# A change to a kernel

A Trainium2 kernel in Tile. Each change is traced through the code before it is run; then its result is given, and at the end why.

## The inputs

From the reference program:

~~~python
D_MODEL = 1024
BATCH = 1
SEQ = 512
DEPTH = 1
MEM_LEN = 256
N_BRANCH = 3
MIX_W = D_MODEL // 2
CONV_K = 3
SB_HEADS = 8
SB_HEAD_DIM = MIX_W // SB_HEADS
SB_BLOCK = 128
RET_HEADS = 4
RET_HEAD_DIM = MIX_W // RET_HEADS
RET_CHUNK = 128
XA_HEADS = 4
XA_HEAD_DIM = D_MODEL // XA_HEADS
D_FF = 4 * D_MODEL
ROPE_BASE = 10000.0
EPS = 1e-6
SPLIT_POINTS = tuple(MIX_W * i for i in range(1, 11))
IN_COLS = 10 * MIX_W + N_BRANCH * D_MODEL
kernel_name = "hybrid_gated_conv_stickbreak_retention_block"
_drawn_inputs = setup_inputs
def setup_inputs(seed: int = 0) -> dict:
    key = jax.random.key(seed)
    ks = jax.random.split(key, 20)
    f32 = jnp.float32
    def nrm(k, shape, scale):
        return jax.random.normal(k, shape, f32) * scale
    return {
        "x": nrm(ks[0], (BATCH, SEQ, D_MODEL), 1.0),
        "mem": nrm(ks[1], (BATCH, MEM_LEN, D_MODEL), 1.0),
        "norm_mix_g": 1.0 + nrm(ks[2], (DEPTH, D_MODEL), 0.02),
        "w_in": nrm(ks[3], (DEPTH, D_MODEL, IN_COLS), D_MODEL ** -0.5),
        "b_gate": nrm(ks[4], (DEPTH, N_BRANCH, D_MODEL), 0.02),
        "conv_w": nrm(ks[5], (DEPTH, CONV_K, MIX_W), CONV_K ** -0.5),
        "conv_b": nrm(ks[6], (DEPTH, MIX_W), 0.02),
        "ret_norm_g": 1.0 + nrm(ks[7], (DEPTH, MIX_W), 0.02),
        "w_branch": nrm(ks[8], (DEPTH, N_BRANCH, MIX_W, D_MODEL), MIX_W ** -0.5),
        "w_o": nrm(ks[9], (DEPTH, D_MODEL, D_MODEL), D_MODEL ** -0.5),
        "norm_xa_g": 1.0 + nrm(ks[10], (DEPTH, D_MODEL), 0.02),
        "norm_mem_g": 1.0 + nrm(ks[11], (DEPTH, D_MODEL), 0.02),
        "w_xq": nrm(ks[12], (DEPTH, D_MODEL, D_MODEL), D_MODEL ** -0.5),
        "w_xkv": nrm(ks[13], (DEPTH, D_MODEL, 2 * D_MODEL), D_MODEL ** -0.5),
        "w_xo": nrm(ks[14], (DEPTH, D_MODEL, D_MODEL), D_MODEL ** -0.5),
        "norm_mlp_g": 1.0 + nrm(ks[15], (DEPTH, D_MODEL), 0.02),
        "w_up": nrm(ks[16], (DEPTH, D_MODEL, D_FF), D_MODEL ** -0.5),
        "w_down": nrm(ks[17], (DEPTH, D_FF, D_MODEL), D_FF ** -0.5),
        "final_g": 1.0 + nrm(ks[18], (D_MODEL,), 0.02),
    }
def setup_inputs(seed=0):
    import zlib
    import numpy as np
    out = dict(_drawn_inputs(seed))
    spreads = {}
    factors = {'b_gate': 8.0,
     'conv_b': 5.815,
     'ret_norm_g': 8.0,
     'norm_xa_g': 8.0,
     'norm_mem_g': 8.0,
     'norm_mlp_g': 9.959,
     'final_g': 8.51}
    for name, (base, spread) in spreads.items():
        noise = np.random.default_rng([zlib.crc32(name.encode()), seed]).standard_normal(out[name].shape)
        drawn = base * np.exp(spread * noise) if base else spread * noise
        out[name] = __import__('jax').numpy.asarray(drawn.astype(out[name].dtype))
    for name, factor in factors.items():
        out[name] = (out[name] * factor).astype(out[name].dtype)
    return out
~~~

## The kernel

This version passes the check below.

~~~python
from contextlib import ExitStack
import numpy as np
import concourse.bass as bass
import concourse.tile as tile
from concourse import mybir
from concourse.masks import make_identity
from concourse._compat import with_exitstack
F32 = mybir.dt.float32
F32R = mybir.dt.float32r
AF = mybir.ActivationFunctionType
ALU = mybir.AluOpType
P = 128
T = 512
D = 1024
KT = D // P
NT = T // P
MEM = 256
W = 512
SBH, SBD = 8, 64
RH, RD = 4, 128
XH, XD = 4, 256
FF = 4096
EPS = 1e-6
CW = 1024
C_BG, C_CW, C_CB, C_RG = 0, 24, 36, 40
C_N = 44
UNITS, SCRS = 31, 12
RAWS, WBUFS, AHEAD = 3, 5, 1
@with_exitstack
def trunk_kernel(ctx: ExitStack, tc: tile.TileContext, x, mem, par, rot, dqd, kdec, g_mix, g_xa, g_mem, g_mlp,
                 g_fin, w_in, w_br, w_o, w_xq, w_xk, w_xv, w_xo, w_up, w_down, out):
    nc = tc.nc
    te, act, dve, pool = nc.tensor, nc.scalar, nc.vector, nc.gpsimd
    const = ctx.enter_context(tc.tile_pool(name="const", bufs=1))
    wpool = ctx.enter_context(tc.tile_pool(name="wpool", bufs=1))
    upool = ctx.enter_context(tc.tile_pool(name="upool", bufs=1))
    spool = ctx.enter_context(tc.tile_pool(name="spool", bufs=1))
    small = ctx.enter_context(tc.tile_pool(name="small", bufs=4))
    psum = ctx.enter_context(tc.tile_pool(name="psum", bufs=4, space=bass.MemoryType.PSUM))
    def unit(name, shape=(P, 2, 512), dt=F32R):
        return upool.tile(list(shape), dt, name=name, tag="u", bufs=UNITS)
    def scr(name, shape=(P, 512), dt=F32):
        return spool.tile(list(shape), dt, name=name, tag="s", bufs=SCRS)
    def mmps(name="mm"):
        return psum.tile([P, 512], F32, name=name, tag="mm", bufs=4)
    def atps(name="at"):
        return psum.tile([P, 512], F32, name=name, tag="at", bufs=4)
    class Split:
        def __init__(self, name, n, cols=512):
            self.per = 1024 // cols
            self.n, self.cols = n, cols
            self.h = [unit(name + "_h", (P, self.per, cols)) for _ in range(n // self.per)]
            self.l = [unit(name + "_l", (P, self.per, cols)) for _ in range(n // self.per)]
        def __call__(self, k):
            return self.h[k // self.per][:, k % self.per, :], self.l[k // self.per][:, k % self.per, :]
        def span(self, k, n, sl):
            assert k % self.per + n <= self.per
            u, o = k // self.per, k % self.per
            return self.h[u][:, o:o + n, sl], self.l[u][:, o:o + n, sl]
    ident = const.tile([P, P], F32, name="ident")
    make_identity(nc, ident)
    half = const.tile([P, 4], F32, name="half")
    pool.memset(half, -0.5)
    ones = const.tile([P, 512], F32, name="ones")
    pool.memset(ones, 1.0)
    prm = const.tile([P, C_N], F32, name="prm")
    kdt = const.tile([P, RH], F32, name="kdt")
    def load_g(g, eng=None):
        g_bc = unit("g_bc", (P, D), F32)
        (eng or act).dma_start(out=g_bc, in_=g.rearrange("(o d) -> o d", o=1).broadcast_to([P, D]))
        return g_bc
    def load_x():
        xs = [unit("x", (P, D), F32) for _ in range(NT)]
        for t in range(NT):
            act.dma_start(out=xs[t], in_=x[t * P:(t + 1) * P, :])
        return xs
    class Stream:
        def __init__(self, keys):
            self.keys = keys
            self.raw, self.parts = {}, {}
            self.nd = self.ns = 0
        def load(self, n):
            while self.nd < min(n, len(self.keys)):
                raw = wpool.tile([P, CW], F32, name="w_raw", bufs=RAWS)
                t, c = self.keys[self.nd]
                nc.sync.dma_start(out=raw, in_=t[c])
                self.raw[self.nd] = raw
                self.nd += 1
        def pump(self, i, ahead):
            while self.ns < min(len(self.keys), i + ahead):
                self.load(self.ns + RAWS)
                raw = self.raw.pop(self.ns)
                wh = wpool.tile([P, CW], F32R, name="w_hi", bufs=WBUFS)
                wl = wpool.tile([P, CW], F32R, name="w_lo", bufs=WBUFS)
                act.copy(out=wh, in_=raw)
                dve.tensor_tensor(out=wl, in0=raw, in1=wh.bitcast(F32), op=ALU.subtract)
                self.parts[self.ns] = (wh, wl)
                self.ns += 1
    plan = []
    def item(fn, *chunks):
        plan.append((chunks, fn))
    def capture(build):
        n = len(plan)
        build()
        got = plan[n:]
        del plan[n:]
        return got
    def run_plan():
        keys, index = [], {}
        for chunks, _ in plan:
            for t, c in chunks:
                k = (t.tensor.name, c)
                if k not in index:
                    index[k] = len(keys)
                    keys.append((t, c))
        st = S["stream"] = Stream(keys)
        done = 0
        for chunks, fn in plan:
            if chunks:
                ids = [index[(t.tensor.name, c)] for t, c in chunks]
                new = max(done, max(ids) + 1)
                st.pump(new, AHEAD)
                done = new
                fn(*[st.parts[i] for i in ids])
            else:
                fn()
        plan.clear()
    def split(hi, lo, src):
        act.copy(out=hi, in_=src)
        dve.tensor_tensor(out=lo, in0=src, in1=hi.bitcast(F32), op=ALU.subtract)
    def split_scaled(hi, lo, src, s):
        act.activation(out=hi, in_=src, func=AF.Copy, scale=s)
        dve.scalar_tensor_tensor(out=lo, in0=src, scalar=s, in1=hi.bitcast(F32),
                                 op0=ALU.mult, op1=ALU.subtract)
    def mm3(ps, lh, ll, rh, rl, first, last):
        te.matmul(ps, lh, rh, start=first, stop=False)
        te.matmul(ps, lh, rl, start=False, stop=False)
        te.matmul(ps, ll, rh, start=False, stop=last)
    def wv(w, a):
        return [t.rearrange("p (a b) -> p a b", a=a) for t in w]
    def proj_t(ps, w, a, sl=slice(None), nk=8, c0=0):
        wh, wl = wv(w, nk)
        for k in range(nk):
            ah, al = a(k)
            mm3(ps, wh[:, k, c0:c0 + P], wl[:, k, c0:c0 + P], ah[:, sl], al[:, sl], k == 0, k == nk - 1)
    def proj_m(ps, ws, a, t, k0, nk):
        for i, w in enumerate(ws):
            wh, wl = wv(w, 2)
            for j in range(2):
                k = k0 + 2 * i + j
                ah, al = a(k)
                sl = slice(t * P, (t + 1) * P)
                mm3(ps, ah[:, sl], al[:, sl], wh[:, j, :], wl[:, j, :], k == 0, k == nk - 1)
    def items_m(src, c0, a, done, nt=NT, tok_outer=False):
        chunks = [(src, c0 + i) for i in range(4)]
        if tok_outer:
            pss = {}
            for t in range(nt):
                def mm(*ws, t=t):
                    pss[t] = mmps()
                    proj_m(pss[t], ws, a(), t, 0, 8)
                item(mm, *chunks)
                item(lambda t=t: done(t, pss[t]))
        else:
            pss = []
            for i in range(4):
                def fn(w, i=i):
                    if i == 0:
                        pss.extend(mmps() for _ in range(nt))
                    for t in range(nt):
                        proj_m(pss[t], [w], a(), t, 2 * i, 8)
                        if i == 3:
                            done(t, pss[t])
                item(fn, chunks[i])
    def rstd_of(ms, n):
        r = small.tile([P, n], F32, name="rstd")
        pool.tensor_tensor(out=r, in0=ms, in1=half[:, :n], op=ALU.pow)
        return r
    def sumsq(src, c, ss, dst):
        cs = slice(c * 512, (c + 1) * 512)
        act.activation(out=dst[:, cs], in_=src[:, cs], func=AF.Square, accum_out=ss[:, c:c + 1])
    def norm_rstd(ss):
        ms = small.tile([P, 1], F32, name="ms")
        dve.tensor_tensor(out=ms, in0=ss[:, 0:1], in1=ss[:, 1:2], op=ALU.add)
        dve.tensor_scalar(out=ms, in0=ms, scalar1=1.0 / D, scalar2=EPS, op0=ALU.mult, op1=ALU.add)
        return rstd_of(ms, 1)
    def norm_begin(key, src):
        S["xn", key] = unit("xn", (P, D), F32)
        S["ss", key] = small.tile([P, 2], F32, name="ss", bufs=6)
        sumsq(src, 0, S["ss", key], S["xn", key])
    def norm_end(key, src, g_bc):
        xn, ss = S["xn", key], S.pop(("ss", key))
        sumsq(src, 1, ss, xn)
        r = norm_rstd(ss)
        dve.scalar_tensor_tensor(out=xn, in0=src, scalar=r, in1=g_bc, op0=ALU.mult, op1=ALU.mult)
    def norm_T(key, dst, t):
        xn = S.pop(("xn", key))
        for g in range(2):
            ps = atps()
            for k in range(4):
                c = g * 4 + k
                te.transpose(ps[:, k * P:(k + 1) * P], xn[:, c * P:(c + 1) * P], ident)
            pv = ps.rearrange("p (a b) -> p a b", a=4)
            for o in range(0, 4, dst.per):
                hi, lo = dst.span(g * 4 + o, dst.per, slice(t * P, (t + 1) * P))
                split(hi, lo, pv[:, o:o + dst.per, :])
    S = {}
    def first_loads():
        xs = S["xs"] = [unit("x", (P, D), F32) for _ in range(NT)]
        ld = lambda t: nc.sync.dma_start(out=xs[t], in_=x[t * P:(t + 1) * P, :])
        st = S["stream"]
        ld(0)
        S["g"] = load_g(g_mix, nc.sync)
        act.preload_act_table_set("natural_log_exp_and_others")
        st.load(2)
        ld(1)
        st.load(3)
        ld(2)
        ld(3)
        act.dma_start(out=prm, in_=par)
        act.dma_start(out=kdt, in_=kdec)
        S["hT"] = Split("hT", KT)
    def norm_x0(t):
        norm_begin(t, S["xs"][t])
        norm_end(t, S["xs"][t], S["g"])
    hT = lambda: S["hT"]
    item(first_loads)
    item(lambda: norm_x0(0))
    item(lambda: norm_T(0, S["hT"], 0))
    def item_t(fn, src, c, a=hT, sl=slice(None)):
        def go(w):
            ps = mmps()
            proj_t(ps[:, sl], w, a(), sl)
            fn(ps)
        item(go, (src, c))
    sec = lambda i: 4 * i
    def sv_alloc():
        S["v"] = [unit("sb_v", (P, 2, 4, 2 * SBD)) for _ in range(4)]
    def sv_done(t, ps):
        for i in range(2):
            dst = S["v"][2 * i + t // 2][:, t % 2]
            split(dst[:, :, 0:SBD], dst[:, :, SBD:2 * SBD],
                  ps[:, i * 256:(i + 1) * 256].rearrange("p (a d) -> p a d", a=4))
    item(sv_alloc)
    sv = capture(lambda: items_m(w_in, sec(5), hT, sv_done, tok_outer=True))
    for t in range(NT):
        plan.append(sv[2 * t])
        if t < NT - 1:
            item(lambda t=t: norm_x0(t + 1))
        plan.append(sv[2 * t + 1])
        if t < NT - 1:
            item(lambda t=t: norm_T(t + 1, S["hT"], t + 1))
    def sq_done(m):
        def fn(ps):
            q = S["sq", m] = unit("sb_q")
            split_scaled(q[:, 0, :], q[:, 1, :], ps, SBD ** -0.5)
        return fn
    def sk_done(m):
        def fn(ps):
            k = S["sk", m] = unit("sb_k")
            split(k[:, 0, :], k[:, 1, :], ps)
        return fn
    def diag(ap):
        pool.affine_select(out=ap, in_=ap, pattern=[[-1, P]], base=0, channel_multiplier=1,
                           compare_op=ALU.is_gt, fill=0.0)
    def sb_scores(hd, tb):
        hp, e = divmod(hd, 2)
        q, k = S["sq", hp], S["sk", hp]
        rows = slice(64 * e, 64 * e + 64)
        s = (tb + 1) * P
        tsl = slice(tb * P, s)
        z = atps("z")
        mm3(z[:, :s], q[rows, 0, tsl], q[rows, 1, tsl], k[rows, 0, :s], k[rows, 1, :s], True, True)
        e1 = scr("sb_e")
        act.activation(out=e1[:, :s], in_=z[:, :s], func=AF.Abs)
        act.activation(out=e1[:, :s], in_=e1[:, :s], func=AF.Exp, scale=-1.0)
        act.activation(out=e1[:, :s], in_=e1[:, :s], func=AF.Ln, bias=1.0)
        dve.scalar_tensor_tensor(out=e1[:, :s], in0=z[:, :s], scalar=0.0, in1=e1[:, :s],
                                 op0=ALU.max, op1=ALU.add)
        diag(e1[:, tsl])
        suf = scr("sb_suf")
        dve.tensor_tensor_scan(out=suf[:, :s][:, ::-1], data0=ones[:, :s], data1=e1[:, :s][:, ::-1],
                               initial=0.0, op0=ALU.mult, op1=ALU.add)
        dve.tensor_tensor(out=suf[:, :s], in0=z[:, :s], in1=suf[:, :s], op=ALU.subtract)
        act.activation(out=suf[:, :s], in_=suf[:, :s], func=AF.Exp)
        diag(suf[:, tsl])
        S["a", hd, tb] = suf
    def sb_transpose(hd, tb):
        a = S.pop(("a", hd, tb))
        n = tb + 1
        aps = atps("aT")
        for sb in range(n):
            te.transpose(aps[:, sb * P:(sb + 1) * P], a[:, sb * P:(sb + 1) * P], ident)
        src = aps[:, :n * P].rearrange("p (a b) -> p a b", b=P)
        if tb == 0:
            S["aT", hd, 0] = unit("sb_a0", (P, 2, 4, P))
        if tb == 2:
            S["aT", hd, 1] = [unit("sb_a1", (P, 8, P)) for _ in range(2)]
        if tb < 2:
            u = S["aT", hd, 0]
            hi, lo = u[:, 0], u[:, 1]
            o = tb
        else:
            hi, lo = S["aT", hd, 1]
            o = 3 * (tb - 2)
        split(hi[:, o:o + n, :], lo[:, o:o + n, :], src)
    def sb_out(hd, tp):
        if tp == 0:
            S["o", hd] = atps("o")
        o = S["o", hd]
        hl = S.pop(("aT", hd, tp))
        hl = [hl[:, 0], hl[:, 1]] if tp == 0 else hl
        ostart = [0, 1] if tp == 0 else [0, 3]
        nblk = 1 if tp == 0 else 3
        for sb in range(nblk + 1):
            vv = S["v"][2 * (hd // 4) + sb // 2][:, sb % 2, hd % 4, :]
            for i in range(2):
                if sb < nblk:
                    step = ostart[1] - ostart[0]
                    rhs = hl[i][:, sb:sb + step + 1:step, :]
                    dst = o[:, 2 * tp * P:(2 * tp + 2) * P]
                else:
                    rhs = hl[i][:, ostart[1] + sb, :]
                    dst = o[:, (2 * tp + 1) * P:(2 * tp + 2) * P]
                te.matmul(dst, vv, rhs, start=sb == 0 and i == 0, stop=sb == nblk and i == 1,
                          skip_group_check=True)
        if tp == 1:
            hp, e = divmod(hd, 2)
            rows = slice(64 * e, 64 * e + 64)
            if e == 0:
                S["op", hp] = scr("sb_o")
            op = S["op", hp]
            act.copy(out=op[rows, :], in_=o[64:128, :])
            dve.tensor_tensor(out=op[rows, :], in0=o[0:64, :], in1=op[rows, :], op=ALU.add)
            if e == 1:
                u = S["sb", hp] = unit("sb_out")
                split(u[:, 0, :], u[:, 1, :], op)
                del S["op", hp]
            del S["o", hd]
    def branch(name):
        return lambda: (lambda k: (S[name, k][:, 0, :], S[name, k][:, 1, :]))
    def cc_done(m):
        def fn(ps):
            S["cc"] = scr("cv_c")
            act.copy(out=S["cc"], in_=ps)
        return fn
    def ch_done(m):
        def fn(ps):
            u = S["cu"] = scr("cv_u", (P, 514))
            pool.memset(u[:, 0:2], 0.0)
            dve.tensor_tensor(out=u[:, 2:514], in0=ps, in1=S["cc"], op=ALU.mult)
        return fn
    def cb_done(m):
        def fn(ps):
            u, cv = S["cu"], S["cc"]
            w_ = lambda i: prm[:, C_CW + i * 4 + m:C_CW + i * 4 + m + 1]
            dve.tensor_scalar(out=cv, in0=u[:, 0:512], scalar1=w_(0),
                              scalar2=prm[:, C_CB + m:C_CB + m + 1], op0=ALU.mult, op1=ALU.add)
            for i in (1, 2):
                dve.scalar_tensor_tensor(out=cv, in0=u[:, i:i + 512], scalar=w_(i), in1=cv,
                                         op0=ALU.mult, op1=ALU.add)
            dve.tensor_tensor(out=cv, in0=ps, in1=cv, op=ALU.mult)
            o = S["cv", m] = unit("cv_out")
            split(o[:, 0, :], o[:, 1, :], cv)
        return fn
    def ret_tables():
        S["rot"] = unit("rot", (P, 2, 512), F32)
        S["dqd"] = unit("dqd", (P, 2, RH, P), F32)
        act.dma_start(out=S["rot"], in_=rot)
        act.dma_start(out=S["dqd"], in_=dqd)
        S["rv"] = [unit("r_v", (P, 2, 512), F32) for _ in range(2)]
    def rv_done(t, ps):
        act.copy(out=S["rv"][t // 2][:, t % 2, :], in_=ps)
    def rot_done(h, i):
        def fn(ps):
            if i == 0:
                S["rqk", h] = unit("r_qk", (P, 2, 512), F32)
            dst = S["rqk", h][:, i, :]
            sw = scr("r_sw")
            act.copy(out=sw[0:64, :], in_=ps[64:128, :])
            act.copy(out=sw[64:128, :], in_=ps[0:64, :])
            pool.tensor_tensor(out=sw, in0=sw, in1=S["rot"][:, 1, :], op=ALU.mult)
            dve.tensor_tensor(out=dst, in0=ps, in1=S["rot"][:, 0, :], op=ALU.mult)
            dve.tensor_tensor(out=dst, in0=dst, in1=sw, op=ALU.add)
        return fn
    def t_item(fn, s, m):
        item_t(fn, w_in, sec(s) + m)
    t_item(sq_done(0), 3, 0)
    t_item(sk_done(0), 4, 0)
    def sqk(m):
        t_item(sq_done(m), 3, m)
        t_item(sk_done(m), 4, m)
    def conv(m):
        t_item(cc_done(m), 1, m)
        t_item(ch_done(m), 2, m)
        t_item(cb_done(m), 0, m)
    def rqk(h):
        t_item(rot_done(h, 0), 6, h)
        t_item(rot_done(h, 1), 7, h)
    def fillers():
        sqk(1), conv(0), conv(1), conv(2), sqk(2), conv(3)
        item(ret_tables)
        rqk(0), sqk(3), rqk(1), rqk(2), rqk(3)
        items_m(w_in, sec(8), hT, rv_done, tok_outer=True)
    steps = [(hd, tb) for hd in range(SBH) for tb in range(NT)]
    fill = capture(fillers)
    def dec(i, h):
        return S["dqd"][:, i, h:h + 1, :].broadcast_to([P, NT, P])
    v4 = lambda ap: ap.rearrange("p (n i) -> p n i", n=NT)
    gam = [float(1.0 - 2.0 ** (-5.0 - h)) for h in range(RH)]
    def rg_done(h):
        def fn(ps):
            sg = S["sg", h] = scr("r_sg")
            act.activation(out=sg, in_=ps, func=AF.Sigmoid)
            dve.tensor_tensor(out=sg, in0=ps, in1=sg, op=ALU.mult)
        return fn
    def ret_a(h):
        qk = S["rqk", h]
        hs = slice(h * P, (h + 1) * P)
        sc = atps("sc")
        kt_ = atps("kt")
        for n in range(NT):
            sl = slice(n * P, (n + 1) * P)
            te.matmul(sc[:, sl], qk[:, 1, sl], qk[:, 0, sl], start=True, stop=True)
            if n < NT - 1:
                te.transpose(kt_[:, sl], qk[:, 1, sl], ident)
        scT = S["scT", h] = scr("r_sc")
        dve.tensor_tensor(out=v4(scT), in0=v4(sc), in1=dec(0, h), op=ALU.mult)
        kd = scr("r_kd")
        act.activation(out=kd[:, :3 * P], in_=kt_[:, :3 * P], func=AF.Copy, scale=kdt[:, h:h + 1])
        qd = S["qd", h] = scr("r_qd")
        pool.tensor_tensor(out=v4(qd), in0=v4(qk[:, 0, :]), in1=dec(1, h), op=ALU.mult)
        kv = atps("kv")
        for n in range(NT - 1):
            sl = slice(n * P, (n + 1) * P)
            te.matmul(kv[:, sl], kd[:, sl], S["rv"][n // 2][:, n % 2, hs], start=True, stop=True)
        st = S["st", h] = scr("r_st")
        act.copy(out=st[:, 0:P], in_=kv[:, 0:P])
        for n in range(1, NT - 1):
            sl = slice(n * P, (n + 1) * P)
            dve.scalar_tensor_tensor(out=st[:, sl], in0=st[:, (n - 1) * P:n * P], scalar=gam[h] ** P,
                                     in1=kv[:, sl], op0=ALU.mult, op1=ALU.add)
    def ret_b(h):
        hs = slice(h * P, (h + 1) * P)
        o = atps("ro")
        scT, qd, st = S.pop(("scT", h)), S.pop(("qd", h)), S.pop(("st", h))
        for n in range(NT):
            sl = slice(n * P, (n + 1) * P)
            te.matmul(o[:, sl], scT[:, sl], S["rv"][n // 2][:, n % 2, hs], start=True, stop=n == 0)
            if n > 0:
                te.matmul(o[:, sl], qd[:, sl], st[:, (n - 1) * P:n * P], start=False, stop=True)
        mv = small.tile([P, NT, 2], F32, name="r_mv")
        for n in range(NT):
            bs = small.tile([P, 6], F32, name="r_bs")
            dve.bn_stats(out=bs, in_=o[:, n * P:(n + 1) * P])
            dve.bn_aggr(out=mv[:, n, :], in_=bs)
        ve = small.tile([P, NT], F32, name="r_ve")
        dve.tensor_scalar(out=ve, in0=mv[:, :, 1], scalar1=EPS, scalar2=None, op0=ALU.add)
        rs = rstd_of(ve, NT)
        on = S["on", h] = scr("r_on")
        for n in range(NT):
            sl = slice(n * P, (n + 1) * P)
            dve.tensor_scalar(out=on[:, sl], in0=o[:, sl], scalar1=mv[:, n, 0:1],
                              scalar2=rs[:, n:n + 1], op0=ALU.subtract, op1=ALU.mult)
    def ret_c(h):
        on, sg = S.pop(("on", h)), S.pop(("sg", h))
        oT = atps("roT")
        for n in range(NT):
            sl = slice(n * P, (n + 1) * P)
            te.transpose(oT[:, sl], on[:, sl], ident)
        dve.scalar_tensor_tensor(out=sg, in0=oT, scalar=prm[:, C_RG + h:C_RG + h + 1], in1=sg,
                                 op0=ALU.mult, op1=ALU.mult)
        u = S["rt", h] = unit("rt_out")
        split(u[:, 0, :], u[:, 1, :], sg)
    def gates(n, name):
        for d in range(KT):
            def fn(wg, wb, d=d):
                ps = mmps()
                proj_t(ps, wg, hT())
                gt = scr("gt")
                bcol = C_BG + n * KT + d
                act.activation(out=gt, in_=ps, func=AF.Sigmoid, bias=prm[:, bcol:bcol + 1])
                ps2 = mmps()
                proj_t(ps2, wb, branch(name)(), nk=4, c0=(d % 2) * P)
                if n == 0 and d % 2 == 0:
                    S["mg", d // 2] = unit("mg", (P, 2, 512), F32)
                m = S["mg", d // 2][:, d % 2, :]
                if n == 0:
                    dve.tensor_tensor(out=m, in0=ps2, in1=gt, op=ALU.mult)
                else:
                    dve.tensor_tensor(out=gt, in0=ps2, in1=gt, op=ALU.mult)
                    dve.tensor_tensor(out=m, in0=m, in1=gt, op=ALU.add)
                if n == 2:
                    if d == 0:
                        S["mgs"] = Split("mgs", KT)
                    hi, lo = S["mgs"](d)
                    split(hi, lo, m)
            item(fn, (w_in, 40 + n * KT + d), (w_br, n * 4 + d // 2))
    def second():
        for h in range(RH):
            t_item(rg_done(h), 9, h)
        gates(0, "cv")
    g = capture(second)
    nfill = 0
    nafter = 0
    for i in range(len(steps) + 2):
        if i < len(steps):
            item(lambda st=steps[i]: sb_scores(*st))
        else:
            plan.append(g[nafter])
            nafter += 1
        want = min(len(fill), (i + 1) * len(fill) // len(steps) + 1)
        while nfill < want:
            plan.append(fill[nfill])
            nfill += 1
        if 1 <= i <= len(steps):
            item(lambda st=steps[i - 1]: sb_transpose(*st))
        if 2 <= i:
            hd, tb = steps[i - 2]
            if tb % 2 == 1:
                item(lambda hd=hd, tb=tb: sb_out(hd, tb // 2))
    chain = [(ret_a, 0), (ret_a, 1), (ret_b, 0), (ret_b, 1), (ret_c, 0), (ret_a, 2), (ret_c, 1),
             (ret_a, 3), (ret_b, 2), (ret_b, 3), (ret_c, 2), (ret_c, 3)]
    for it, (f, h) in zip(g[nafter:] + [None] * nafter, chain):
        if it:
            plan.append(it)
        item(lambda f=f, h=h: f(h))
    def mem_norm():
        g_bc = load_g(g_mem)
        S["mT"] = Split("mT", KT, MEM)
        for t in range(2):
            m_sb = unit("m_sb", (P, D), F32)
            act.dma_start(out=m_sb, in_=mem[t * P:(t + 1) * P, :])
            norm_begin(t, m_sb)
            norm_end(t, m_sb, g_bc)
            norm_T(t, S["mT"], t)
    gates(1, "sb")
    item(mem_norm)
    gates(2, "rt")
    def add_x(c):
        def done(t, ps):
            dst = S["x"][t][:, c * 512:(c + 1) * 512]
            dve.tensor_tensor(out=dst, in0=ps, in1=dst, op=ALU.add)
        return done
    def reload_x():
        S["x"] = load_x()
    def proj_norm(src, a, g, after):
        items_m(src, 0, a, add_x(0))
        def begin():
            S["g"] = load_g(g)
            S["hT"] = Split("hT", KT)
            for t in range(NT):
                norm_begin(t, S["x"][t])
        item(begin)
        its = capture(lambda: items_m(src, 4, a, add_x(1), tok_outer=True))
        for t in range(NT):
            plan.extend(its[2 * t:2 * t + 2])
            item(lambda t=t: norm_end(t, S["x"][t], S["g"]))
            if t > 0:
                item(lambda t=t: norm_T(t - 1, S["hT"], t - 1))
        after(lambda: item(lambda: norm_T(NT - 1, S["hT"], NT - 1)))
    item(reload_x)
    def xk_alloc():
        S["kT"] = Split("xk", KT, MEM)
        S["xv"] = Split("xv", 2, D)
    item(xk_alloc)
    def xk_done(d):
        def fn(ps):
            hi, lo = S["kT"](d)
            split(hi, lo, ps[:, :MEM])
        return fn
    def xv_done(c):
        def fn(t, ps):
            hi, lo = S["xv"](t)
            cs = slice(c * 512, (c + 1) * 512)
            split(hi[:, cs], lo[:, cs], ps)
        return fn
    def kv_proj(last_T):
        for d in range(KT):
            item_t(xk_done(d), w_xk, d, a=lambda: S["mT"], sl=slice(0, MEM))
            if d == 3:
                last_T()
        items_m(w_xv, 0, lambda: S["mT"], xv_done(0), nt=2)
    proj_norm(w_o, lambda: S["mgs"], g_xa, kv_proj)
    def xq_done(d):
        def fn(ps):
            if d == 0:
                S["xq"] = Split("xq", KT)
            hi, lo = S["xq"](d)
            split_scaled(hi, lo, ps, XD ** -0.5)
        return fn
    def xa_scores(h, tp):
        sc = atps("xsc")
        for i in range(2):
            sl = slice((2 * tp + i) * P, (2 * tp + i + 1) * P)
            for k in range(2):
                d = 2 * h + k
                qh, ql = S["xq"](d)
                mm3(sc[:, i * MEM:(i + 1) * MEM], qh[:, sl], ql[:, sl], *S["kT"](d), k == 0, k == 1)
        nmx = small.tile([P, 2], F32, name="x_mx")
        dve.tensor_reduce(out=nmx, in_=sc.rearrange("p (a b) -> p a b", a=2),
                          axis=mybir.AxisListType.X, op=ALU.max)
        dve.tensor_scalar(out=nmx, in0=nmx, scalar1=-1.0, scalar2=None, op0=ALU.mult)
        p = S["xp", h, tp] = scr("x_p")
        sm = small.tile([P, 2], F32, name="x_sm")
        for i in range(2):
            act.activation(out=p[:, i * MEM:(i + 1) * MEM], in_=sc[:, i * MEM:(i + 1) * MEM],
                           func=AF.Exp, bias=nmx[:, i:i + 1], accum_out=sm[:, i:i + 1])
        dve.reciprocal(out=sm, in_=sm)
        for i in range(2):
            dve.tensor_scalar(out=p[:, i * MEM:(i + 1) * MEM], in0=p[:, i * MEM:(i + 1) * MEM],
                              scalar1=sm[:, i:i + 1], scalar2=None, op0=ALU.mult)
    def xa_transpose(h, tp):
        p = S.pop(("xp", h, tp))
        pp = atps("xpp")
        for i in range(2):
            for k in range(2):
                te.transpose(pp[:, (k * 2 + i) * P:(k * 2 + i + 1) * P],
                             p[:, i * MEM + k * P:i * MEM + (k + 1) * P], ident)
        if tp == 0:
            S["pT", h] = [unit("xpT") for _ in range(2)]
        hi, lo = S["pT", h]
        sl = slice(tp * 2 * P, (tp + 1) * 2 * P)
        split(hi[:, :, sl], lo[:, :, sl], pp.rearrange("p (a b) -> p a b", a=2))
    def xa_out(h):
        if h == 0:
            S["xo"] = Split("xo", KT)
        ph, pl = S.pop(("pT", h))
        for d in (2 * h, 2 * h + 1):
            ps = mmps()
            cs = slice(d * P, (d + 1) * P)
            for m in range(2):
                vh, vl = S["xv"](m)
                mm3(ps, vh[:, cs], vl[:, cs], ph[:, m, :], pl[:, m, :], m == 0, m == 1)
            hi, lo = S["xo"](d)
            split(hi, lo, ps)
    xv1 = capture(lambda: items_m(w_xv, 4, lambda: S["mT"], xv_done(1), nt=2))
    for i in range(KT + 4):
        if i < KT:
            item_t(xq_done(i), w_xq, i)
        else:
            plan.append(xv1[i - KT])
        h, tp = divmod(i - 2, 2)
        if 0 <= h < XH:
            item(lambda h=h, tp=tp: xa_scores(h, tp))
        h, tp = divmod(i - 3, 2)
        if 0 <= h < XH:
            item(lambda h=h, tp=tp: xa_transpose(h, tp))
            if tp == 1 and h < 2:
                item(lambda h=h: xa_out(h))
    item(lambda: xa_out(2))
    item(lambda: xa_out(3))
    def up_done(d):
        def fn(ps):
            if d == 0:
                S["u"] = Split("u", KT)
            r = scr("relu")
            act.activation(out=r, in_=ps, func=AF.Relu)
            dve.tensor_tensor(out=r, in0=r, in1=r, op=ALU.mult)
            hi, lo = S["u"](d)
            split(hi, lo, r)
        return fn
    def first_up(last_T):
        n, pss = 4, {}
        for half_ in range(2):
            for d in range(n):
                def go(w, d=d, half_=half_):
                    if half_ == 0:
                        pss[d] = mmps()
                    sl = slice(256 * half_, 256 * half_ + 256)
                    proj_t(pss[d][:, sl], w, hT(), sl)
                    if half_ == 1:
                        up_done(d)(pss[d])
                item(go, (w_up, d))
                if half_ == 0 and d == 1:
                    last_T()
        for d in range(n, KT):
            item_t(up_done(d), w_up, d)
    proj_norm(w_xo, lambda: S["xo"], g_mlp, first_up)
    for r in range(4):
        if r > 0:
            for d in range(KT):
                item_t(up_done(d), w_up, KT * r + d)
        items_m(w_down, 8 * r, lambda: S["u"], add_x(0))
        if r < 3:
            items_m(w_down, 8 * r + 4, lambda: S["u"], add_x(1))
    def final_begin():
        S["g"] = load_g(g_fin)
        for t in range(NT):
            norm_begin(t, S["x"][t])
    def final(t):
        y, ss = S["xn", t], S["ss", t]
        sumsq(S["x"][t], 1, ss, y)
        r = norm_rstd(ss)
        for c, eng in ((0, nc.sync), (1, act)):
            cs = slice(c * 512, (c + 1) * 512)
            dve.scalar_tensor_tensor(out=y[:, cs], in0=S["x"][t][:, cs], scalar=r, in1=S["g"][:, cs],
                                     op0=ALU.mult, op1=ALU.mult)
            eng.dma_start(out=out[t * P:(t + 1) * P, cs], in_=y[:, cs])
    item(final_begin)
    its = capture(lambda: items_m(w_down, 28, lambda: S["u"], add_x(1), tok_outer=True))
    for t in range(NT):
        plan.extend(its[2 * t:2 * t + 2])
        item(lambda t=t: final(t))
    run_plan()
def _tables():
    f = np.float32
    pos = np.arange(T, dtype=f)
    inv = (f(10000.0) ** (-np.arange(0, RD, 2, dtype=f) / f(RD))).astype(f)
    ang = (pos[:, None] * inv[None, :]).astype(f).astype(np.float64)
    cos, sin = np.cos(ang).T, np.sin(ang).T
    lg = np.log1p(-np.exp2(-5.0 - np.arange(RH)))
    i = np.arange(P, dtype=np.float64)
    scale = RD ** -0.5
    rel = i[None, :] - i[:, None]
    rot, dqd, kd = np.zeros((P, 2, T)), np.zeros((P, 2, RH, P)), np.zeros((P, RH))
    rot[:, 0] = np.concatenate([cos, cos], 0)
    rot[:, 1] = np.concatenate([-sin, sin], 0)
    for h in range(RH):
        dqd[:, 0, h] = np.where(rel >= 0, np.exp(np.maximum(rel, 0) * lg[h]), 0) * scale
        dqd[:, 1, h] = np.exp((i + 1) * lg[h])[None, :]
        kd[:, h] = np.exp((P - 1 - i) * lg[h]) * scale
    return rot.astype(f), dqd.astype(f), kd.astype(f)
def _pack_t(w):
    n = w.shape[1]
    return w.reshape(KT, P, n // P, P).transpose(2, 1, 0, 3).reshape(n // P, P, CW)
def _pack_m(w):
    k, n = w.shape
    return w.reshape(k // 256, 2, P, n // 512, 512).transpose(3, 0, 2, 1, 4).reshape(-1, P, CW)
def _pack_b(w):
    n = w.shape[1]
    return w.reshape(4, P, n // 256, 256).transpose(2, 1, 0, 3).reshape(n // 256, P, CW)
def _lay_out(i):
    a = {k: np.asarray(v) for k, v in i.items()}
    w_in = a["w_in"][0]
    secs = [(_pack_m if s in (5, 8) else _pack_t)(w_in[:, s * W:(s + 1) * W]) for s in range(10)]
    col = lambda v: v.reshape(-1, P).T
    par = np.concatenate([col(a["b_gate"][0]), col(a["conv_w"][0]), col(a["conv_b"][0]),
                          col(a["ret_norm_g"][0])], axis=1)
    rot, dqd, kdec = _tables()
    xkv = a["w_xkv"][0]
    return {
        "x": a["x"][0],
        "mem": a["mem"][0],
        "par": par,
        "rot": rot,
        "dqd": dqd,
        "kdec": kdec,
        "g_mix": a["norm_mix_g"][0], "g_xa": a["norm_xa_g"][0], "g_mem": a["norm_mem_g"][0],
        "g_mlp": a["norm_mlp_g"][0], "g_fin": a["final_g"],
        "w_in": np.concatenate(secs + [_pack_t(w_in[:, 10 * W:])], axis=0),
        "w_br": np.concatenate([_pack_b(a["w_branch"][0, n]) for n in range(3)], axis=0),
        "w_o": _pack_m(a["w_o"][0]),
        "w_xq": _pack_t(a["w_xq"][0]),
        "w_xk": _pack_t(xkv[:, :D]),
        "w_xv": _pack_m(xkv[:, D:]),
        "w_xo": _pack_m(a["w_xo"][0]),
        "w_up": _pack_t(a["w_up"][0]),
        "w_down": np.concatenate([_pack_m(a["w_down"][0, r * D:(r + 1) * D]) for r in range(4)], axis=0),
    }
_INS = ["x", "mem", "par", "rot", "dqd", "kdec", "g_mix", "g_xa", "g_mem", "g_mlp", "g_fin", "w_in", "w_br", "w_o",
        "w_xq", "w_xk", "w_xv", "w_xo", "w_up", "w_down"]
_OUTS = [((T, D), "float32")]
def kernel(**inputs):
    import concourse.bacc as _bacc
    from concourse.bass_utils import run_bass_kernel_spmd as _run
    laid = _lay_out(inputs)
    nc = _bacc.Bacc("TRN2", target_bir_lowering=False, num_devices=1)
    arrays, args = {}, []
    for name in _INS:
        a = np.ascontiguousarray(laid[name])
        arrays[f"in_{name}_dram"] = a
        args.append(nc.dram_tensor(f"in_{name}_dram", a.shape, mybir.dt.from_np(a.dtype), kind="ExternalInput").ap())
    for i, (shape, dtype) in enumerate(_OUTS):
        dt = mybir.dt.from_np(np.dtype(dtype))
        args.append(nc.dram_tensor(f"out_{i}_dram", shape, dt, kind="ExternalOutput").ap())
    with tile.TileContext(nc, schedule_with_timeline_sim=True) as tc:
        trunk_kernel(tc, *args)
    r = _run(nc, [arrays], core_ids=[0])
    return r.results[0]["out_0_dram"].reshape(1, T, D)
~~~

## The check

Each version is built for the chip and then run in the instruction-level simulator with its race detector on. The run must end, and the outputs must be finite and agree with the reference within bounds. A version can fail by a data race, a semaphore race, a deadlock, NaN or inf, wrong values, a read of memory that it has not written, or a refusal by the build. The simulator fills memory that was never written with NaN and refuses most reads of bytes that still belong to an earlier tile. Tile gives a tile its slot at its first write; tiles of one tag take their slots in the order in which the code first writes them, while other ready work may be reordered; a deadlock over slots is found when the kernel is built.

## Change 1, to the kernel above

~~~diff
--- before.py
+++ after.py
@@ -24,7 +24,7 @@
 CW = 1024
 C_BG, C_CW, C_CB, C_RG = 0, 24, 36, 40
 C_N = 44
-UNITS, SCRS = 31, 12
+UNITS, SCRS = 25, 12
 RAWS, WBUFS, AHEAD = 3, 5, 1
 @with_exitstack
 def trunk_kernel(ctx: ExitStack, tc: tile.TileContext, x, mem, par, rot, dqd, kdec, g_mix, g_xa, g_mem, g_mlp,
~~~

### Trace

1. Diff, one hunk: `UNITS, SCRS = 31, 12` becomes `25, 12`. `UNITS` feeds only `unit()`, tag "u" of `upool`. Each slot is 1024 fp32, 4 KiB per partition. Tag "s", the PSUM tags "mm" and "at", the weight buffers, shapes and indices stay as they were.

2. Space: the tag falls from 124 KiB to 100 KiB per partition, so no overflow can arise from this hunk. No operand of any instruction changes, so legality is unaffected.

3. The remaining question is whether 25 slots hold everything that must be alive together. A "u" tile takes its slot at first write, in code order, and gives it back after its last reader. The start holds xs 4, g 1, hT 8 (`Split("hT", KT)` has per = 2, so 4 h + 4 l), one xn and v 4. That is 18, which fits.

4. First trips of the steps loop: hT 8, v 4, sq0/sk0 2, and at i=0 `want` = 1*35//32+1 = 2, giving sq1/sk1. That makes 16. Each head adds "sb_a0" 1 and "sb_a1" 2, so at i=3 with cv0 the count is 20. This closes below 25.

5. Middle trip, i=17. `fill` has 35 items: sqk1 at 0-1, conv0-2 at 2-10, sqk2 at 11-12, conv3 at 13-15, tables at 16, rqk0 at 17-18, sqk3 at 19-20, rqk1-3 at 21-26, rv at 27-34. `want` is 20, so sq3 is written. Held: hT 8, v 4, sq2/sk2 2, sb0 1, cv 4, rot/dqd 2, rqk0 1, aT(3,1) 2, sq3 1 = 25. Then `sb_transpose(4,0)` wants a 26th.

6. Does step 5 already deadlock? Not certainly. The matmuls of `sb_out(3,1)` come later in code, but need only aT(3,1), v and the existing PSUM tile o(3). As ready work they may be moved ahead and free two slots. Code-order counting is therefore too strict, and only tiles whose last readers depend on the blocked write should be counted.

7. Last head, i=31: `want` = min(35, 36), so all fillers are in. `sb_transpose(7,2)` runs `S["aT", hd, 1] = [unit("sb_a1", (P, 8, P)) for _ in range(2)]`. Which earlier tiles cannot be released before both are written?
 - hT 8: read until `gates(2, "rt")`, after gates(1) in the order of tag "mm"; gates(1) needs sb3, a later "u" tile.
 - cv 4: `proj_t(ps2, wb, branch(name)(), nk=4, ...)` reads all four through d=7 of gates(0), whose "mg" units are later "u" tiles.
 - sb0, sb1, sb2: 3, read by gates(1) up to d=7, behind sb3.
 - v[2], v[3]: 2, read by `sb_out(7,1)`, which takes aT(7,1) as rhs.
 - rqk0..3 4, dqd 1, rv 2: read by ret_a/ret_b.
 Sum: 8+4+3+2+4+1+2 = 24.

8. Could ret_a run early and release rqk? Tag "at" has 4 slots, written in the order aps(7,2), o(7), aps(7,3), then ret_a's sc and kt. The tile kt needs aps(7,2) released, and its reader is the split into aT(7,1). So `te.transpose(kt_[:, sl], qk[:, 1, sl], ident)` is stuck behind the blocked write, and all four rqk, dqd and rv stay. The others do let go: rot after rqk3's last item, sq3/sk3 after scores(7,3), and aT(7,0) after `sb_out(7,0)`, whose o(7) still finds an "at" slot.

9. With 24 held, `act.copy(out=hi, ...)` takes slot 25 for the hi unit. The write `dve.tensor_tensor(out=lo, ...)` needs a 26th. Could hi be freed first? Its last reader is the sb=3, i=0 matmul of `sb_out(7,1)`, which follows matmuls reading lo into the same columns of o(7). It also needs split(7,3) of the same unit. So hi waits for lo, and lo waits for a slot. A cycle.

10. Have all 24 been written by then? rv[1] is first written at fill item 32, reached at i=29 (30*35//32+1 = 33). sb2 is written at i=25, cv3 at i=13, and rqk3 by item 25. Yes, all precede lo in "u" order, whatever other work is reordered.

11. Data hazards: slot reuse is gated by releases, so fewer slots add waits and leave no access unordered. No stale read or race follows.

12. Weighing: 26 slots are unavoidable at head 7 and only 25 exist. This is certain on every schedule. An earlier block in the middle heads would be the same kind of fault. The forecast is a deadlock over tag "u", found when the kernel is built.

Verdict before the run: it deadlocks (chance of passing: 3 in 100).

### Result

The version deadlocked.

~~~text
DeadlockException: Deadlock detected!
Tile sb_a1_1665 (needed by I-1667, InstTensorTensor from kernel.py::130) is waiting for a slot of tag 'u' of pool 'upool' (bufs=25); all of that tag's slots are held by cv_out_1040, cv_out_1316, cv_out_679, cv_out_865, dqd_1351, hT_h_103, hT_h_104, hT_h_105, hT_h_106, hT_l_107, hT_l_108, hT_l_109, hT_l_110, r_qk_1407, r_qk_1653, rot_1350, sb_a1_1664, sb_k_1141, sb_k_1599, sb_out_1058, sb_out_1550, sb_q_1107, sb_q_1532, sb_v_141, sb_v_142.
Tile z_1838 (needed by I-1839, InstMatmult from kernel.py::136) is waiting for a slot of tag 'at' of pool 'psum' (bufs=4); all of that tag's slots are held by aT_1660, aT_1725, aT_1822, o_1668.
Tile mm_2000 (needed by I-2001, InstMatmult from kernel.py::136) is waiting for a slot of tag 'mm' (without tag= or offset=, a tile's tag is its name) of pool 'psum' (bufs=4); all of that tag's slots are held by mm_1753, mm_1791, mm_1859, mm_1917.
Tile w_hi_2295 (needed by I-2297, InstTensorCopy from kernel.py::95) is waiting for a slot of tag 'w_hi' (without tag= or offset=, a tile's tag is its name) of pool 'wpool' (bufs=5); all of that tag's slots are held by w_hi_1913, w_hi_1978, w_hi_1984, w_hi_1990, w_hi_1996.
Tile w_raw_2334 (needed by I-2335, InstDMACopy from kernel.py::86) is waiting for a slot of tag 'w_raw' (without tag= or offset=, a tile's tag is its name) of pool 'wpool' (bufs=3); all of that tag's slots are held by w_raw_1988, w_raw_1994, w_raw_2293.
If the tiles on a line above must be live at the same time, raise bufs= for their tag or give some of them another tag.
  line 777, in kernel: with tile.TileContext(nc, schedule_with_timeline_sim=True) as tc:
~~~

## Why change 1 failed

Another version passed the same check. Against the failing version:

~~~diff
--- before.py
+++ after.py
@@ -24,7 +24,7 @@
 CW = 1024
 C_BG, C_CW, C_CB, C_RG = 0, 24, 36, 40
 C_N = 44
-UNITS, SCRS = 25, 12
+UNITS, SCRS = 31, 12
 RAWS, WBUFS, AHEAD = 3, 5, 1
 @with_exitstack
 def trunk_kernel(ctx: ExitStack, tc: tile.TileContext, x, mem, par, rot, dqd, kdec, g_mix, g_xa, g_mem, g_mlp,
@@ -181,13 +181,16 @@
         act.activation(out=dst[:, cs], in_=src[:, cs], func=AF.Square, accum_out=ss[:, c:c + 1])
     def norm_rstd(ss):
         ms = small.tile([P, 1], F32, name="ms")
-        dve.tensor_tensor(out=ms, in0=ss[:, 0:1], in1=ss[:, 1:2], op=ALU.add)
-        dve.tensor_scalar(out=ms, in0=ms, scalar1=1.0 / D, scalar2=EPS, op0=ALU.mult, op1=ALU.add)
+        dve.scalar_tensor_tensor(out=ms, in0=ss[:, 1:2], scalar=1.0 / D, in1=ss[:, 0:1],
+                                 op0=ALU.mult, op1=ALU.add)
         return rstd_of(ms, 1)
     def norm_begin(key, src):
         S["xn", key] = unit("xn", (P, D), F32)
         S["ss", key] = small.tile([P, 2], F32, name="ss", bufs=6)
-        sumsq(src, 0, S["ss", key], S["xn", key])
+        ss = S["ss", key]
+        sumsq(src, 0, ss, S["xn", key])
+        dve.tensor_scalar(out=ss[:, 0:1], in0=ss[:, 0:1], scalar1=1.0 / D, scalar2=EPS,
+                          op0=ALU.mult, op1=ALU.add)
     def norm_end(key, src, g_bc):
         xn, ss = S["xn", key], S.pop(("ss", key))
         sumsq(src, 1, ss, xn)
~~~

`UNITS` = 25 gives tag "u" too few slots. The message's 25 holders are hT 8, cv_out 4, sb_out 2, sb_q 2, sb_k 2, sb_v 2, r_qk 2, rot, dqd and `sb_a1_1664`.

They place the stop at loop index i=19, `sb_transpose(4,2)`: by then `want` = 20*35//32+1 = 22, so the first rqk1 item has written its unit. The 24 holders other than `sb_a1_1664` have readers still to come: later scores, `sb_out`, the rotations, the retention steps and the gates.

`S["aT", hd, 1] = [unit("sb_a1", (P, 8, P)) for _ in range(2)]` needs two units. `split` writes hi into slot 25, and the `dve.tensor_tensor(out=lo, ...)` needs a 26th. hi is released only after the `sb_out(4,1)` matmuls, which also read lo and the later split of block (4,3).

`aT_1660`, which that split reads, and `o_1668` stay held. With `aT_1725` and `aT_1822` they fill tag "at", so `z_1838` waits. Tag "mm" fills with the rqk2 and rqk3 projections, whose own "u" units come after `sb_a1_1665` in the order of the tag, and `w_hi` and `w_raw` back up behind "mm".

`UNITS, SCRS = 31, 12` cures it by supplying real slots; the other changed lines do not touch this. The deciding rule comes from the message and the code: more "u" tiles must live together than `bufs` provides.

On a chip. The build stops while the instructions are being ordered, so no program exists and nothing reaches a chip.

The trace in hindsight. Steps 7 to 9 decided it: 24 tiles counted as held, then an hi/lo pair sharing the one slot left. The sum in step 7 is right as arithmetic (8+4+3+2+4+1+2 = 24), and the build stops sooner, by the same mechanism, at head 4. Step 8 is false where it says that kt needs aps(7,2) released: the four `sc` matmuls and the multiply into `scT` do not need kt, so the slot of `sc` can pass to kt, and `ret_a(0)` could then release rqk0. So the claim of step 12 that 26 slots are unavoidable at head 7 on every schedule is not proved.

Step 6 rightly refused to call `sb_transpose(4,0)` certain, though it undercounts: `sb_out(3,1)` is also the last reader of v[0] and v[1], so it frees four slots, not two. The trace then jumped past i=19. There the sum is hT 8, cv 4, sb 2, sq/sk 4, v 2, rot/dqd 2, rqk 2 = 24, and the pair makes 26.

The result settles the doubt left in step 12 about an earlier block in the middle heads. No step rested on left-out lines.

To carry over. When a change lowers `bufs` of a tag shared by many long-lived tiles, sum at each multi-tile allocation the tiles whose last readers depend on the blocked write, and add both tiles of an hi/lo pair, since a pair read together needs both slots. Test every head where fillers add residents, not only the last.
